# A change to a kernel

A Trainium2 kernel in raw Bass. Each change is traced through the code before it is run; then its result is given, and at the end why.

## The inputs

From the reference program:

~~~python
D_MODEL = 1024
BATCH = 1
SEQ = 512
DEPTH = 2
CHUNK = 64
N_A_LAYERS = DEPTH // 2
N_B_LAYERS = DEPTH - N_A_LAYERS
A_HEADS = 8
A_DQK = D_MODEL // 16
A_DV = D_MODEL // 8
A_QK = A_HEADS * A_DQK
A_V = A_HEADS * A_DV
A_IN = 2 * A_QK + 2 * A_V + 2 * A_HEADS
B_HEADS = 16
B_DH = D_MODEL // B_HEADS
B_DIM = B_HEADS * B_DH
LEFT_CHUNKS = 8
BAND = (LEFT_CHUNKS + 1) * CHUNK
MAX_REL = 256
N_REL = 2 * MAX_REL + 1
D_FF = -(-8 * D_MODEL // (3 * 256)) * 256
EPS = 1e-6
NEG_INIT = -1e30
DEPTH_2 = 1
HEAD_DIM = 64
DA_HEADS = 4
DA_QK = DA_HEADS * 2 * HEAD_DIM
DA_V = DA_HEADS * 2 * HEAD_DIM
NA_HEADS = 8
NA_W = NA_HEADS * HEAD_DIM
GRID_W = 64
NA_ROWS = 8
NA_COLS = 16
Q_BLOCK = 128
D_FF_2 = int(math.ceil(8 * D_MODEL / 3 / 256) * 256)
IN_COLS = 2 * DA_QK + DA_V + 3 * NA_W + 2 * D_MODEL
NEG = -1e30
_drawn_inputs = setup_inputs
def setup_inputs(seed=0):
    out = dict(first_inputs(seed))
    for name, value in second_inputs(seed + 1).items():
        if name != "x":
            out[name + "_2"] = value
    return out
def setup_inputs(seed=0):
    import zlib
    import numpy as np
    out = dict(_drawn_inputs(seed))
    spreads = {}
    factors = {'b_rel_bias': 3.807,
     'kv_norm_g': 3.245,
     'lambda_q1_2': 8.0,
     'subln_w_2': 3.631,
     'rpb_2': 4.007,
     'post_mix_w_2': 3.373,
     'pre_ffn_w_2': 3.435,
     'post_ffn_w_2': 4.84}
    for name, (base, spread) in spreads.items():
        noise = np.random.default_rng([zlib.crc32(name.encode()), seed]).standard_normal(out[name].shape)
        drawn = base * np.exp(spread * noise) if base else spread * noise
        out[name] = __import__('jax').numpy.asarray(drawn.astype(out[name].dtype))
    for name, factor in factors.items():
        out[name] = (out[name] * factor).astype(out[name].dtype)
    return out
~~~

## The kernel

This version passes the check below. Parts that the changes do not touch are left out, as marked.

~~~python
import math
from contextlib import ExitStack
import concourse.bass as bass
from concourse import mybir
F32 = mybir.dt.float32
F32R = mybir.dt.float32r
ACT = mybir.ActivationFunctionType
ALU = mybir.AluOpType
P = 128
S = 512
D = 1024
DT = D // P
TT = S // P
# ... lines 14 to 20 left out
HALVES = (12, 10)
DA_HEADS = 4
# ... lines 23 to 28 left out
SLOT = 8 * 256
# ... lines 30 to 40 left out
    st = {}
    def add(name, kind, blocks, kt=DT, squares=False):
        st[name] = Stage(name, kind, blocks, kt)
        st[name].squares = squares
# ... lines 45 to 77 left out
        x.b0, x.h0, x.r0, x.s0 = b, h, r, s
# ... lines 79 to 84 left out
        x.next = y
    return st
PIECES = (((4, 4, 4), (4, 4, 4)), ((4, 4, 2), (2, 4, 4)))
def weights_of(stage, i=0):
    if stage.kind == "rows":
        return PIECES[int(stage.name[5])][i // 3][i % 3] * 512
    return stage.kt * {"down": P, "residual": 512}.get(stage.kind, 256)
class Stream:
    def __init__(self, st, names, rate, own=False):
# ... lines 94 to 110 left out
        return next((s for s, e in enumerate(self.ended) if b in e), -1)
# ... lines 112 to 122 left out
C_STEPS, DA_STEPS = 4 * (DA_HEADS + NA_HEADS // 2), 4 * DA_HEADS
# ... lines 124 to 133 left out
def build(nc, x, a_w_in, a_b_gate, a_g_head, a_w_out, b_w_q, b_rel_bias, b_w_o, kv_norm_g, w_kv,
# ... lines 135 to 137 left out
    st = plan()
# ... lines 139 to 142 left out
    with ExitStack() as ctx:
        def sem(name):
            return ctx.enter_context(nc.semaphore(name))
        def sb(name, shape, dt=F32):
# ... lines 147 to 152 stand in the diff
        rowmax = sb("rowmax", [P, P])
        rowsum = sb("rowsum", [P, P])
        rowinv = sb("rowinv", [P, P])
        lam = sb("lam", [P, 8])
        rst = sb("rst", [P, TT, 8])
        xsq = sb("xsq", [P, TT])
        eps = sb("eps", [P, 2])
        stage = sb("stage", [P, 2, SLOT])
        wh = sb("wh", [P, 2, SLOT], F32R)
        wl = sb("wl", [P, 2, SLOT], F32R)
        res = sb("res", [P, DT, S])
        xh = sb("xh", [P, DT, S], F32R)
        xl = sb("xl", [P, DT, S], F32R)
        KB = 1024
        region_base = nc.sbuf_base
        sb("region", [P, 104 * KB // 4])
        def at(name, kb, shape, dt=F32):
            return nc.alloc_sbuf_tensor_at(name, shape, dt, offset=region_base + int(kb * KB))
# ... lines 171 to 173 left out
        acc = at("acc", 48, [P, TT, D])
# ... lines 175 to 177 left out
        gainb = at("gainb", 88, [P, D])
# ... lines 179 to 226 left out
        relb = at("relb", 40, [P, 2, 2, S])
        yh = at("yh", 0, [P, DT, S], F32R)
        yl = at("yl", 16, [P, DT, S], F32R)
# ... lines 230 to 235 stand in the diff
        yah = at("yah", 88, [P, 4, S], F32R)
        yal = at("yal", 96, [P, 4, S], F32R)
# ... lines 238 to 250 left out
        psum = ctx.enter_context(nc.psum_tensor("psum", [P, 8, S], F32))
        ext_dram = nc.dram_tensor("ext_scratch", [B_HEADS, EXT], F32, kind="Internal").ap()
        rp_dram = nc.dram_tensor("rp_scratch", [16, 5, NA_HEADS * 15, 16], F32, kind="Internal").ap()
        w_loaded = [sem("w_loaded0"), sem("w_loaded1")]
        w_hi, w_lo = sem("w_hi"), sem("w_lo")
        mm_done = sem("mm_done")
        half_done, half_out = sem("half_done"), sem("half_out")
        block_out = sem("block_out")
        n_hi, n_lo = sem("n_hi"), sem("n_lo")
        norm_sum = sem("norm_sum")
        norm_root, norm_rs, ss_zero = sem("norm_root"), sem("norm_rs"), sem("ss_zero")
        sq_src, tile_sq, ss_added = sem("sq_src"), sem("tile_sq"), sem("ss_added")
        tile_sq2, ss2_added, fin_step, fin_root, fin_res = (
            sem(n) for n in ("tile_sq2", "ss2_added", "fin_step", "fin_root", "fin_res"))
        rst_t, rst_ready, h_in = sem("rst_t"), sem("rst_ready"), sem("h_in")
        h_sig, h_act, h_full, h_hi, h_lo = sem("h_sig"), sem("h_act"), sem("h_full"), sem("h_hi"), sem("h_lo")
        m_in, m_sig, m_a, m_sum, m_hi, m_lo = (sem(n) for n in ("m_in", "m_sig", "m_a", "m_sum", "m_hi", "m_lo"))
        x_in = [sem(f"x_in{t}") for t in range(TT)]
        gain0_in, gain0_t, gain0_out = sem("gain0_in"), sem("gain0_t"), sem("gain0_out")
        gain_in, small_in, gate_in = sem("gain_in"), sem("small_in"), sem("gate_in")
        q0_in, q0_hi, q0_lo = sem("q0_in"), sem("q0_hi"), sem("q0_lo")
        x_sq, x_sq3, x_root, x_diag, x_rs = sem("x_sq"), sem("x_sq3"), sem("x_root"), sem("x_diag"), sem("x_rs")
        tab_in, tab_step, tab_out = sem("tab_in"), sem("tab_step"), sem("tab_out")
        relb_in, relb_ready = [sem("relb_in0"), sem("relb_in1")], sem("relb_ready")
        q_hi, q_lo = sem("q_hi"), sem("q_lo")
# ... lines 276 to 281 stand in the diff
        wg_hi, wg_lo, g_done, g_step, g_act = sem("wg_hi"), sem("wg_lo"), sem("g_done"), sem("g_step"), sem("g_act")
        gf_in, u_t, u_ready = sem("gf_in"), sem("u_t"), sem("u_ready")
        lam_step, lam_exp, lam_mm = sem("lam_step"), sem("lam_exp"), sem("lam_mm")
        o_step, o_ready = sem("o_step"), sem("o_ready")
        a_gm, a_s, a_d, a_mask, a_p = (sem(n) for n in ("a_gm", "a_s", "a_d", "a_mask", "a_p"))
        a_pv, a_abs, a_max, a_r, a_hs, a_sq, a_ss, a_ln, a_t, a_f, a_y, a_yt, a_hi, a_lo = (
            sem(n) for n in ("a_pv", "a_abs", "a_max", "a_r", "a_hs", "a_sq", "a_ss", "a_ln", "a_t", "a_f",
                             "a_y", "a_yt", "a_hi", "a_lo"))
        s_done, s_biased, s_exp, s_inv, s_prob = (sem(n) for n in ("s_done", "s_biased", "s_exp", "s_inv", "s_prob"))
        t_done, t_out, pv_done, y_hi, y_lo = (sem(n) for n in ("t_done", "t_out", "pv_done", "y_hi", "y_lo"))
        d_sq, d_ss, d_ln, d_rs, d_full, absd_ready, absd_scaled = (
            sem(n) for n in ("d_sq", "d_ss", "d_ln", "d_rs", "d_full", "absd_ready", "absd_scaled"))
        cs_done, cs_sq, cs_add, pm_sum, pm_root, pm_rs = (
            sem(n) for n in ("cs_done", "cs_sq", "cs_add", "pm_sum", "pm_root", "pm_rs"))
        xp_scaled, xp_res, xp_hi, xp_lo, xp_sq, xp_add, xp_zero, xp_sum, xp_root, xp_rs = (
            sem(n) for n in ("xp_scaled", "xp_res", "xp_hi", "xp_lo", "xp_sq", "xp_add", "xp_zero", "xp_sum",
                             "xp_root", "xp_rs"))
        rt_done, rt_out, row_done, row_in, row_sq, row_g, row_bias, row_ln, row_rs, ot_out, stored, gainb_in = (
            sem(n) for n in ("rt_done", "rt_out", "row_done", "row_in", "row_sq", "row_g", "row_bias", "row_ln",
                             "row_rs", "ot_out", "stored", "gainb_in"))
        EVENT = {"A_outB": 0, "down01": 1, "B_outB": 2, "down11": 3}
        SPLIT = {"x": (0, xh, xl, MIX0), "A_outB": (1, x2h, x2l, FFN0), "down01": (2, xh, xl, KVN),
                 "B_outB": (3, x2h, x2l, FFN1), "down11": (4, xh, xl, FINPRE)}
# ... lines 305 to 307 left out
        c_stream = Stream(st, c_names, C_RATE)
        def natural(tile):
            return tile.rearrange("p (r b c) -> p b r c", r=NA_ROWS, b=NCB)
# ... lines 311 to 316 stand in the diff
        OUT_W = [(wh[:, 0], wl[:, 0]), (w1h, w1l), (wh[:, 1], wl[:, 1]), (w3h, w3l)]
        OUT_ORDER = (0, 1, 2, 3, 0, 2, 1, 3)
        def part_bank(name, i):
# ... lines 320 to 334 left out
        def _(sp):
            def sources(name, i):
# ... lines 337 to 339 left out
                if s.kind == "up":
# ... lines 341 to 343 left out
                    c = HALVES[0] * P * int(name[3])
# ... lines 345 to 371 left out
            def load(s, name, j, par):
                b = s.b0 + 2 * j + par if s.blocks > 1 else s.b0
                if not isinstance(b, int) or b >= 2:
                    sp.wait_ge(w_lo, b - 1)
                if s.kind == "merge":
                    c = (b - s.b0) * P
                    for w, r, k in ((w_in[0][:, 4096:5120], 0, DT), (w_branch_a[0], DT, 4), (w_branch_b[0], DT + 4, 4)):
                        dst = stage[:, par, r * P:(r + k) * P].rearrange("p (k n) -> p k n", k=k)
                        sp.dma_start(dst, w[:, bass.ds(c, P)].rearrange("(k p) n -> p k n", p=P)
                                     ).then_inc(w_loaded[par], 16)
# ... lines 382 to 384 left out
                for a in range(2):
                    sp.dma_start(dst[:, a], src[a]).then_inc(w_loaded[par], 16)
# ... lines 387 to 478 left out
            sp.dma_start(out_t[:, TT - 1, S:D], result[:, TT - 1, S:D]).then_inc(stored, 16)
            sp.wait_ge(stored, 16 * (TT + 1))
        @block.gpsimd
        def _(pool):
            nc.gpsimd.memset(ones[:, :], 1.0).then_inc(const, 1)
# ... lines 484 to 486 left out
            nc.gpsimd.memset(eps[:, 0:1], D * EPS).then_inc(const, 1)
            nc.gpsimd.memset(eps[:, 1:2], A_DV * EPS).then_inc(const, 1)
            pool.wait_ge(const, 6)
            nc.gpsimd.affine_select(out=ident[:, :], in_=ones[:, :], compare_op=ALU.is_equal, fill=0.0,
# ... lines 491 to 508 left out
            pool.wait_ge(a_mask, A_HEADS * TT)
            for p in range(B_HEADS // 2):
                pool.wait_ge(relb_in[p % 2], 16 * (p // 2 + 1))
                nc.gpsimd.memset(relb[0:CHUNK, p % 2, :, 0:CHUNK], UP * NEG).then_inc(relb_ready, 1)
            pool.wait_ge(relb_ready, B_HEADS // 2)
            pool.wait_ge(mm_done, st["down11"].b0)
            nc.gpsimd.iota(absd[:, :], pattern=[[2, 896]], base=-768, channel_multiplier=-2,
# ... lines 516 to 522 stand in the diff
        @block.scalar
        def _(act):
            def split(pair, b, par, n, merges=0):
                act.wait_ge(w_loaded[par], (pair + 1) * 32 + merges * 16)
                if not isinstance(b, int) or b >= 2:
                    act.wait_ge(mm_done, b - 1)
                nc.scalar.copy(wh[:, par, 0:n], stage[:, par, 0:n]).then_inc(w_hi, 1)
# ... lines 530 to 533 left out
            def outputs(name, b, i, par):
# ... lines 535 to 537 left out
                for a in range(2 if two else 1):
# ... lines 539 to 542 left out
                    if not isinstance(used, int) or used > 0:
                        act.wait_ge(ss_added, used)
                    if name == "down11" and (not isinstance(t, int) or t >= 2):
# ... lines 546 to 548 left out
                    if name == "down01":
# ... lines 550 to 552 left out
                    if name == "down11":
                        nc.scalar.activation(work[:, 2 + par:3 + par, :], tile, ACT.Square,
                                             scale=gains[:, bass.ds(t + FINAL, 1)]).then_inc(tile_sq2, 1)
            def epilogue(name, b, i, par):
                s = st[name]
                if s.kind == "up":
# ... lines 559 to 562 left out
                    nc.scalar.copy(hidh[:, bass.ds(i, 1), :], work[:, 2 + par:3 + par, :]).then_inc(h_hi, 1)
                elif s.squares:
                    outputs(name, b, i, par)
            def merge_epilogue(j, par):
# ... lines 567 to 572 left out
                nc.scalar.copy(mgh[:, bass.ds(j, 1), :], work[:, 2 * par + 1:2 * par + 2, :]).then_inc(m_hi, 1)
            def merges_before(s, j):
                if s.kind == "merge":
                    return j + 1
                return st["C_merge"].blocks // 2 if s.b0 > st["C_merge"].b0 else 0
            def linear(name, norm=None, begun=False, between=None):
# ... lines 579 to 585 stand in the diff
                def finish(j, par):
                    if s.kind == "merge":
                        merge_epilogue(2 * j + par, par)
# ... lines 589 to 599 left out
                    step(1, 1)
                    between(1)
                run_pairs(nc.scalar, s, step, 2 if between else 1)
# ... lines 603 to 608 stand in the diff
            def split_half(name, j):
                b = st[name].b0 + j
                act.wait_ge(w_loaded[j], (b // 2 + 1) * 32)
                act.wait_ge(mm_done, st[name].b0 - 2)
                nc.scalar.copy(out_hi[name][:, j, :], stage[:, j, 0:1024]).then_inc(w_hi, 1)
            def out_and_up(name, up, root_of):
                o, u = st[name], st[up]
                def split_up(j):
                    act.wait_ge(w_loaded[j], (u.b0 // 2 + 1) * 32)
                    act.wait_ge(mm_done, o.b0 - 1 + j)
                    nc.scalar.copy(wh[:, j, 0:SLOT], stage[:, j, 0:SLOT]).then_inc(w_hi, 1)
# ... lines 620 to 630 left out
                split(u.b0 // 2 + 1, u.b0 + 2, 0, SLOT)
                epilogue(up, u.b0, 0, 0)
            def split_of(b):
# ... lines 634 to 637 left out
                split(b // 2, b, b % 2, weights_of(s), merges_before(s, (b - s.b0) // 2))
# ... lines 639 to 656 left out
            def attention_a():
                split_of(1)
                act.wait_ge(gain_t, 1)
                nc.scalar.copy(gains[:, DT:NGAIN], psum[:, 6, DT:NGAIN]).then_inc(gain_out, 1)
                act.wait_ge(lam_step, 2)
                nc.scalar.activation(lam[0:1, 2:4], lam[0:1, 0:2], ACT.Exp).then_inc(lam_exp, 1)
                act.wait_ge(g_step, 2)
                act.dma_start(gf[:, :], gi[A_HEADS:2 * A_HEADS, :]).then_inc(gf_in, 16)
                split_of(2)
# ... lines 666 to 671 stand in the diff
                nc.scalar.activation(lf[:, :], lf[:, :], ACT.Ln, bias=1.0).then_inc(g_act, 1)
                split_of(3)
                act.wait_ge(g_step, 9)
                nc.scalar.copy(gmx[:, :], gm[:, :]).then_inc(g_act, 1)
                act.wait_ge(u_t, 1)
                turned = psum[:, 6, 0:2 * TT * A_HEADS].rearrange("p (w t h) -> p w t h", w=2, t=TT)
                nc.scalar.copy(ut[:, :, :], turned[:, 0]).then_inc(u_ready, 1)
# ... lines 679 to 723 left out
            def attention_b():
# ... lines 725 to 732 left out
                for s in range(B_STEPS + 2):
# ... lines 734 to 742 left out
                    if 0 <= u < B_STEPS:
                        p, qt = divmod(u, TT)
# ... lines 745 to 811 left out
            def mixer_out():
# ... lines 813 to 850 left out
                def split_ahead(b):
                    act.wait_ge(w_loaded[b % 2], ((up20 + b) // 2 + 1) * 32 + merges * 16)
                    act.wait_ge(mm_done, cout + b + 1)
                    nc.scalar.copy(wh[:, b % 2, 0:SLOT], stage[:, b % 2, 0:SLOT]).then_inc(w_hi, 1)
# ... lines 855 to 877 left out
            def rows_of_rs(n):
                act.wait_ge(rst_t, n)
                nc.scalar.copy(rst[:, :, :], psum[:, TURN_BANK[n], 0:TT * 8].rearrange("p (t h) -> p t h", t=TT)).then_inc(rst_ready, 1)
            def attention_c():
# ... lines 882 to 892 left out
                for s in range(C_STEPS + 2):
# ... lines 894 to 901 left out
                    head = n - 1
                    if 0 <= head < DA_HEADS and part == 2:
                        act.wait_ge(d_ss, head + 1)
                        nc.scalar.activation(ss[:, :], psum[:, 6, :], ACT.Ln, bias=eps[:, 1:2]).then_inc(d_ln, 1)
                        act.wait_ge(d_ln, head + 1)
                        nc.scalar.activation(ss[:, :], ss[:, :], ACT.Exp, scale=-0.5).then_inc(d_rs, 1)
                    if 0 <= head < DA_HEADS and part == 3:
                        act.wait_ge(d_full, head + 1)
                        nc.scalar.copy(yah[:, head, :], yaw[:, head, :]).then_inc(y_hi, 1)
                    u = s - 1
                    if 0 <= u < C_STEPS:
                        qt = u % TT
                        if qt == 0 and u:
                            act.wait_ge(pv_done, C_HEAD0 + u // TT)
                        for a in range(1 if u < DA_STEPS else 2):
                            act.wait_ge(t_done, c_turns(u) + a + 1)
                            k0, k1 = key_tiles(u)
                            nc.scalar.copy(bpt[:, a, k0:k1, qt * P:(qt + 1) * P],
                                           psum[:, 6, 0:width(u)].rearrange("p (k q) -> p k q", q=P)).then_inc(t_out, 1)
                    if part == 1 and head >= 0:
# ... lines 922 to 927 stand in the diff
                    for b in c_stream.splits(s):
                        split_of(b)
                nc.scalar.preload_act_table(ACT.Sigmoid)
# ... lines 931 to 948 left out
            def tile_copy(t):
                act.wait_ge(xt_done, t + 1)
                nc.scalar.copy(res[:, t, :], psum[:, 2 + t % 5, :]).then_inc(xt_out, 1)
            act.wait_ge(gain0_t, 1)
            nc.scalar.activation(gains[:, 0:DT], psum[:, 7, 0:DT], ACT.Identity, scale=math.sqrt(D)).then_inc(gain0_out, 1)
# ... lines 954 to 958 left out
            nc.scalar.copy(wh[:, 0, 0:512], stage[:, 0, 0:512]).then_inc(q0_hi, 1)
# ... lines 960 to 962 left out
            nc.scalar.copy(wgh[:, :, :], wg[:, :, :]).then_inc(wg_hi, 1)
            act.wait_ge(w_loaded[0], 32)
            nc.scalar.copy(wh[:, 0, 512:SLOT], stage[:, 0, 512:SLOT]).then_inc(w_hi, 1)
# ... lines 966 to 981 left out
        def _(dve):
            vec = nc.vector
            def split(b, par, n):
                dve.wait_ge(w_hi, b + 1)
                vec.tensor_tensor(wl[:, par, 0:n], stage[:, par, 0:n], wh[:, par, 0:n].bitcast(F32),
                                  ALU.subtract).then_inc(w_lo, 1)
            def add_square(event, t, buf):
# ... lines 989 to 992 left out
                vec.tensor_tensor(ss[:, :], ss[:, :], work[:, buf, :], ALU.add).then_inc(ss_added, 1)
# ... lines 994 to 1080 left out
            def merge_epilogue(b, j, par):
# ... lines 1082 to 1092 left out
                vec.tensor_tensor(mgl[:, bass.ds(j, 1), :], total.unsqueeze(1),
                                  mgh[:, bass.ds(j, 1), :].bitcast(F32), ALU.subtract).then_inc(m_lo, 1)
            def split_out(b):
                dve.wait_ge(w_hi, cout + b + 1)
                hi, lo = OUT_W[b]
                vec.tensor_tensor(lo[:, 0:SLOT], stage[:, b % 2, 0:SLOT], hi[:, 0:SLOT].bitcast(F32),
                                  ALU.subtract).then_inc(w_lo, 1)
            def mixer_out():
# ... lines 1101 to 1150 left out
                split(up20, 0, SLOT)
                halves(5)
                tiles(0, 4, 7)
                split(up20 + 1, 1, SLOT)
# ... lines 1155 to 1159 left out
                split(up20 + 2, 0, SLOT)
                vec.memset(ss[:, :], 0.0).then_inc(ss_zero, 1)
                dve.wait_ge(xp_rs, 2)
                epilogue("up20", up20, 0, 0)
# ... lines 1164 to 1170 stand in the diff
                def finish(j, par):
                    b = s.b0 + 2 * j + par
                    if s.kind == "merge":
# ... lines 1174 to 1180 left out
                    step(0, 0)
                    step(0, 1)
                run_pairs(vec, s, step, 1)
# ... lines 1184 to 1189 stand in the diff
            def split_half(name, j):
                dve.wait_ge(w_hi, st[name].b0 + j + 1)
                vec.tensor_tensor(out_lo[name][:, j, :], stage[:, j, 0:1024], out_hi[name][:, j, :].bitcast(F32),
                                  ALU.subtract).then_inc(w_lo, 1)
            def out_and_up(name, up, norm_of):
                o, u = st[name], st[up]
                split(u.b0, 0, SLOT)
                for i in range(4):
                    if i == 1:
                        split(u.b0 + 1, 1, SLOT)
# ... lines 1200 to 1202 left out
                    else:
                        dve.wait_ge(mm_done, o.b0 + i // 2 + 1)
# ... lines 1205 to 1208 left out
                split(u.b0 + 2, 0, SLOT)
                epilogue(up, u.b0, 0, 0)
            def split_of(b):
# ... lines 1212 to 1215 left out
                split(b, b % 2, weights_of(s))
# ... lines 1217 to 1219 left out
            def gate_finish(b):
# ... lines 1221 to 1223 left out
                vec.scalar_tensor_tensor(out=z, in0=z, scalar=0.0, in1=otmp[:, :, :].rearrange("p t n -> p (t n)"),
                                         op0=ALU.min, op1=ALU.subtract).then_inc(o_ready, 1)
            def attention_a():
# ... lines 1227 to 1241 left out
                vec.tensor_scalar(gains[:, DT:GHEAD], gains[:, DT:GHEAD], math.sqrt(D), None, ALU.mult).then_inc(gain_ready, 1)
# ... lines 1243 to 1250 left out
                vec.tensor_tensor(lam[0:1, 4:5], lam[0:1, 3:4], lam[0:1, 2:3], ALU.subtract).then_inc(lam_step, 1)
# ... lines 1252 to 1333 left out
            def attention_b():
# ... lines 1335 to 1340 left out
                for s in range(B_STEPS + 3):
                    p, qt = divmod(s, TT)
# ... lines 1343 to 1354 left out
                    if qt == 2 and p >= 1:
                        dve.wait_ge(y_hi, p)
                        vec.tensor_tensor(yl[:, p - 1, :], psum[:, 7, :], yh[:, p - 1, :].bitcast(F32),
                                          ALU.subtract).then_inc(y_lo, 1)
# ... lines 1359 to 1371 left out
            def norm_scale(k):
                dve.wait_ge(norm_root, k)
                vec.reciprocal(rs[:, :], rs[:, :]).then_inc(norm_rs, 1)
                if k != 4:
                    vec.memset(ss[:, :], 0.0).then_inc(ss_zero, 1)
# ... lines 1377 to 1393 left out
            def rows(name):
                s, half = st[name], int(name[5])
                def row_ready(c, t):
                    if t < TT - 1:
                        dve.wait_ge(row_done, 3 * (2 * half + c) + t + 1)
# ... lines 1399 to 1404 stand in the diff
                        vec.scalar_tensor_tensor(out=result[:, t, c], in0=acc[:, t, c], scalar=rowrs[:, 1, t:t + 1],
                                                 in1=result[:, t, c], op0=ALU.mult, op1=ALU.add).then_inc(ot_out, 1)
                for i in range(s.blocks):
                    b = s.b0 + i + 1
                    if i + 1 < s.blocks:
                        split(b, b % 2, weights_of(s, i + 1))
                    elif s.next:
                        split(b, b % 2, weights_of(s.next))
                    if half == 1 and i == 4:
                        dve.wait_ge(row_sq, TT)
                        vec.tensor_scalar(rowrs[:, 0, :], rowsq[:, 0, :], 1.0 / D, EPS, ALU.mult, ALU.add
# ... lines 1416 to 1420 left out
                    for t in range(TT):
                        piece, ps = acc[:, t, c * S:(c + 1) * S], psum[:, bank + t, :]
                        row_ready(c, t)
                        if half == 0:
                            last = vec.tensor_copy(piece, ps)
                        else:
                            if t == 0:
                                dve.wait_ge(block_out, st["down20"].b0 + 6)
                            last = vec.tensor_tensor(piece, piece, ps, ALU.add).then_inc(row_in, 1)
# ... lines 1430 to 1452 left out
            def attention_c():
# ... lines 1454 to 1464 left out
                for s in range(C_STEPS + 3):
                    n, qt = divmod(s, TT)
                    head = n - 1
                    if s < C_STEPS:
                        if s < DA_STEPS:
                            dve.wait_ge(absd_scaled, n + 1)
                        elif qt == 0:
                            dve.wait_ge(rpt_in[n % 2], 256 * ((n - DA_HEADS) // 2 + 1))
# ... lines 1473 to 1491 left out
                    if qt == 3 and 0 <= head < DA_HEADS:
                        dve.wait_ge(d_rs, head + 1)
# ... lines 1494 to 1496 left out
                    if qt == 0 and 1 <= head <= DA_HEADS:
                        dve.wait_ge(y_hi, C_HEAD0 + head)
                        vec.tensor_tensor(yal[:, head - 1, :], yaw[:, head - 1, :],
                                          yah[:, head - 1, :].bitcast(F32), ALU.subtract).then_inc(y_lo, 1)
                    if qt == 2 and head >= DA_HEADS:
                        dve.wait_ge(y_hi, C_HEAD0 + head + 1)
                        vec.tensor_tensor(natural(ybl[:, head - DA_HEADS, :]), by_block(psum[:, 7, :], True),
                                          natural(ybh[:, head - DA_HEADS, :].bitcast(F32)),
                                          ALU.subtract).then_inc(y_lo, 1)
# ... lines 1506 to 1510 left out
                    if s == DA_STEPS + 2:
                        dve.wait_ge(pv_done, C_HEAD0 + DA_HEADS)
                        vec.memset(bpt[:, :, 1, 3 * P:4 * P], 0.0).then_inc(pt_zero, 1)
                    if s < C_STEPS:
# ... lines 1515 to 1525 left out
                                                     in1=rows[0], op0=ALU.mult, op1=ALU.add).then_inc(s_prob, 1)
                        else:
# ... lines 1528 to 1533 stand in the diff
            def squares_of(t):
                dve.wait_ge(x_in[t], 16)
# ... lines 1536 to 1544 left out
            vec.tensor_tensor(wl[:, 0, 0:512], stage[:, 0, 0:512], wh[:, 0, 0:512].bitcast(F32),
                              ALU.subtract).then_inc(q0_lo, 1)
            tile_lo(1)
            dve.wait_ge(wg_hi, 1)
            vec.tensor_tensor(wgl[:, :, :], wg[:, :, :], wgh[:, :, :].bitcast(F32), ALU.subtract).then_inc(wg_lo, 1)
            dve.wait_ge(w_hi, 1)
            vec.tensor_tensor(wl[:, 0, 512:SLOT], stage[:, 0, 512:SLOT], wh[:, 0, 512:SLOT].bitcast(F32),
                              ALU.subtract).then_inc(w_lo, 1)
# ... lines 1553 to 1579 left out
        def _(pe):
            mm = nc.tensor.matmul
# ... lines 1582 to 1607 left out
            def out_of(b):
                if isinstance(b, int) and 0 <= b - st["up21"].b0 < 2:
                    return st["down20"].b0 + 3
                return b - 1
            def multiply(name, b, par, first, bank=None):
                s = st[name]
                pe.wait_ge(w_lo, b + 1)
                if bank is None:
                    bank = 2 * par
                    if not isinstance(b, int) or b >= 2:
                        pe.wait_ge(block_out, out_of(b))
                if first:
                    sem_, count = ready(name)
# ... lines 1621 to 1626 stand in the diff
                        for k in range(kt):
                            if first and t == 0:
                                pe.wait_ge(sem_, count + k + 1)
                            last = three(o, inh[:, k, t * P:(t + 1) * P], inl[:, k, t * P:(t + 1) * P],
                                         whp[:, k * 256:(k + 1) * 256], wlp[:, k * 256:(k + 1) * 256],
                                         k == 0, k == kt - 1)
                elif s.kind == "down":
                    for k in range(kt):
                        if first:
                            pe.wait_ge(sem_, count + k + 1)
                        last = three(psum[:, 2 * par, :], whp[:, k * P:(k + 1) * P], wlp[:, k * P:(k + 1) * P],
                                     inh[:, k, :], inl[:, k, :], k == 0, k == kt - 1)
                else:
                    order = [(a, k) for k in range(kt) for a in range(2)] if first else [
                        (a, k) for a in range(2) for k in range(kt)]
                    for a, k in order:
# ... lines 1643 to 1645 left out
                        last = three(psum[:, 2 * par + a, :], whp[:, c:c + P], wlp[:, c:c + P],
                                     inh[:, k, :], inl[:, k, :], k == 0, k == kt - 1)
                last.then_inc(mm_done, 1)
            def unit(s, i, u):
                b = s.b0 + i
                par = b % 2
                if u == 0:
                    pe.wait_ge(w_lo, b + 1)
                    pe.wait_ge(block_out, b - 1)
                inh, inl = inputs(s.name)
                whp, wlp = wh[:, par], wl[:, par]
# ... lines 1657 to 1670 left out
                if u == s.units - 1:
                    last.then_inc(mm_done, 1)
# ... lines 1673 to 1675 left out
            def attention_a():
                for k in range(DT):
# ... lines 1678 to 1682 left out
                    if k == 2:
                        pe.wait_ge(w_lo, 1)
# ... lines 1685 to 1688 left out
                    if k == DT - 1:
                        last.then_inc(mm_done, 1)
# ... lines 1691 to 1768 left out
            def attention_b():
# ... lines 1770 to 1775 left out
                for s in range(B_STEPS + 2):
                    p, qt = divmod(s, TT)
# ... lines 1778 to 1811 left out
            def attention_c():
# ... lines 1813 to 1819 left out
                for s in range(C_STEPS + 2):
                    n, qt = divmod(s, TT)
                    head = n - 1
                    if s < C_STEPS:
                        if qt == 0 and n % 2 == 0:
# ... lines 1825 to 1829 left out
                        for a in range(2):
                            rows = slice(DH * a, DH * a + DH)
                            mm(psum[:, 4 + a, 0:width(s)], t[rows, n % 4, qt * P:(qt + 1) * P],
                               t[rows, 4 + n % 4, k0 * P:k1 * P], start=True, stop=True).then_inc(s_done, 1)
                    if head >= 0 and qt == 1:
                        pe.wait_ge(t_out, c_turns(TT * n))
                        pe.wait_ge(y_lo, C_HEAD0 + head)
                        if head < DA_HEADS:
                            pe.wait_ge(block_out, st[f"C_va{head // 2}"].b0 + 1)
                        else:
                            pe.wait_ge(v_in, 512 * ((head - DA_HEADS) // 2 + 1))
                        if head < DA_HEADS:
                            for k in range(TT):
                                last = mm(psum[:, 7, :], cva[:, k, head * P:(head + 1) * P], bpt[:, 0, k, :],
                                          start=(k == 0), stop=(k == TT - 1))
                        else:
                            if head == DA_HEADS:
                                pe.wait_ge(pt_zero, 1)
                            for k, q0, q1 in ((1, 0, 4), (2, 1, 4), (0, 0, 2), (3, 2, 4)):
                                for a in range(2):
                                    c = (head - DA_HEADS) * P + DH * a
                                    last = mm(psum[DH * a:DH * a + DH, 7, q0 * P:q1 * P], cvb[:, k, c:c + DH],
# ... lines 1852 to 1860 stand in the diff
                    if summing:
                        units_of(c_stream, s, 1, 3)
                    for a in range(2):
                        if 0 <= u < C_STEPS and (a == 0 or u >= DA_STEPS):
# ... lines 1865 to 1867 left out
                            if a == 0 and summing:
                                pe.wait_ge(d_ln, head + 1)
# ... lines 1870 to 1881 left out
            def merge(b, par, first=False):
                pe.wait_ge(w_lo, b + 1)
                pe.wait_ge(block_out, b - 1)
                k = 0
                for bank, inh, inl, kt in ((0, xh, xl, DT), (1, yah, yal, 4), (2, ybh, ybl, 4)):
                    if first and bank == 2:
                        pe.wait_ge(block_out, b)
                        pe.wait_ge(y_lo, C_HEAD0 + DA_HEADS + NA_HEADS // 2)
# ... lines 1890 to 1893 left out
                last.then_inc(mm_done, 1)
            def out_and_up(name, up, norm):
# ... lines 1896 to 1900 left out
                def quarter(i):
                    j = i // 2
                    if i % 2 == 0:
                        pe.wait_ge(w_lo, o.b0 + j + 1)
# ... lines 1905 to 1915 left out
                    last.then_inc(mm_done if i % 2 else half_done, 1)
                def pair(m, b):
                    if m == 0:
                        pe.wait_ge(w_lo, u.b0 + b + 1)
# ... lines 1920 to 1926 left out
                    if m == 3:
                        last.then_inc(mm_done, 1)
# ... lines 1929 to 1957 left out
            def norm_total(k):
# ... lines 1959 to 1962 left out
                mm(psum[:, 4, :], ones[:, :], ss[:, :], start=True, stop=True).then_inc(norm_sum, 1)
            def mixer_out():
# ... lines 1965 to 1973 left out
                def half_up(b, h, a, ks=range(DT)):
                    for k in ks:
                        if b == 0 and (h == 1 or a == 0):
                            pe.wait_ge(xp_lo, 8 * h + k + 1)
                        c = (a * DT + k) * P
                        last = three(psum[:, 2 * b + a, HALF[h]], wh[:, b, c:c + P], wl[:, b, c:c + P],
                                     xh[:, k, HALF[h]], xl[:, k, HALF[h]], k == 0, k == DT - 1)
                    return last
                for h in range(8):
                    if h < 4:
                        pe.wait_ge(w_lo, cout + h + 1)
# ... lines 1985 to 2000 left out
                    if h == 4:
                        half_product(4, 1, range(4))
                        pe.wait_ge(cs_add, 8)
                        mm(psum[:, 4, HALF[0]], ones[:, :], ss[:, HALF[0]], start=True, stop=True).then_inc(pm_sum, 1)
                    half_product(h, 1, range(4 if h == 4 else 0, DT)).then_inc(cs_done if h < 4 else mm_done, 1)
                for b in range(2):
                    pe.wait_ge(w_lo, up20 + b + 1)
# ... lines 2008 to 2019 stand in the diff
                last.then_inc(mm_done, 1)
                half_up(1, 1, 0, range(2))
                pe.wait_ge(xp_add, 16)
                mm(psum[:, 7, HALF[1]], ones[:, :], ssx[:, HALF[1]], start=True, stop=True).then_inc(xp_sum, 1)
                half_up(1, 1, 0, range(2, DT))
                half_up(1, 1, 1).then_inc(mm_done, 1)
# ... lines 2026 to 2059 left out
            def rows(name):
                s, half = st[name], int(name[5])
                sem_, count = ready(name)
                for i in range(s.blocks):
                    c, m = divmod(i, 3)
                    par, bank, k0, kn = (s.b0 + i) % 2, TT * ((half + c) % 2), sum(PIECES[half][c][:m]), PIECES[half][c][m]
                    pe.wait_ge(w_lo, s.b0 + i + 1)
# ... lines 2067 to 2071 left out
                    if m < 2:
# ... lines 2073 to 2081 left out
                        last.then_inc(mm_done, 1)
                    else:
                        if c == 0:
                            pe.wait_ge(sem_, count + s.kt)
                        for t in range(TT):
                            for kk in range(kn):
                                last = product(kk, t)
                            last.then_inc(row_done if t < TT - 1 else mm_done, 1)
# ... lines 2090 to 2147 left out
~~~

## The check

Each version is built for the chip and then run in the instruction-level simulator with its race detector on. The run must end, and the outputs must be finite and agree with the reference within bounds. A version can fail by a data race, a semaphore race, a deadlock, NaN or inf, wrong values, a read of memory that it has not written, or a refusal by the build. The simulator fills memory that was never written with NaN and refuses most reads of bytes that still belong to an earlier tile.

## Change 1, to the kernel above

~~~diff
--- before.py
+++ after.py
@@ -147,6 +147,7 @@
             return ctx.enter_context(nc.sbuf_tensor(name, shape, dt))
         ident = sb("ident", [P, P])
         ones = sb("ones", [P, P])
+        ones_r = sb("ones_r", [P, P], F32R)
         gains = sb("gains", [P, NGAIN + DT])
         ss = sb("ss", [P, S])
         rs = sb("rs", [P, S])
@@ -230,6 +231,10 @@
         cva = at("cva", 16, [P, TT, 512])
         qkb = at("qkb", 24, [P, DT, S])
         cvn = at("cvn", 82, [P, TT, 256])
+        ssh = at("ssh", 86, [P, S], F32R)
+        ssl = at("ssl", 62, [P, S], F32R)
+        ownh = at("ownh", 50, [P, HALVES[1] * P], F32R)
+        ownl = at("ownl", 55, [P, HALVES[1] * P], F32R)
         cvb = at("cvb", 40, [P, TT, 512])
         absd = at("absd", 56, [P, 896])
         rpt = at("rpt", 72, [P, 2, 2, 5, P])
@@ -276,6 +281,7 @@
         rpt_in = [sem("rpt_in0"), sem("rpt_in1")]
         rp_out = sem("rp_out")
         v_in, pt_zero = sem("v_in"), sem("pt_zero")
+        ones_ready, d_hi, d_lo = sem("ones_ready"), sem("d_hi"), sem("d_lo")
         const = sem("const")
         gain_t, gain_out, gain_ready = sem("gain_t"), sem("gain_out"), sem("gain_ready")
         xt_done, xt_out = sem("xt_done"), sem("xt_out")
@@ -311,6 +317,7 @@
         def by_block(tile, turned=False):
             v = tile.rearrange("p (b r c) -> p b r c", r=NA_ROWS, b=NCB)
             return v[:, :, ::-1, ::-1] if turned else v
+        OWN = ("down01", "down11")
         TURN_BANK = {1: 6, 2: 4}
         HALF = [slice(0, S // 2), slice(S // 2, S)]
         cout, up20 = st["C_out"].b0, st["up20"].b0
@@ -516,7 +523,7 @@
                            allow_small_or_imprecise_dtypes=True).then_inc(absd_ready, 1)
             pool.wait_ge(gainb_in, 16)
             for c in range(2):
-                for t in range(TT):
+                for t in range(TT - c):
                     piece = acc[:, t, c * S:(c + 1) * S]
                     pool.wait_ge(row_sq, TT * c + t + 1)
                     nc.gpsimd.tensor_tensor(piece, piece, gainb[:, c * S:(c + 1) * S], ALU.mult).then_inc(row_g, 1)
@@ -579,7 +586,8 @@
                 s = st[name]
                 def step(j, par):
                     b = s.b0 + 2 * j + par
-                    split(s.b0 // 2 + j + par, b + 1, 1 - par, weights_of(s), merges_before(s, j + par))
+                    if not (name in OWN and isinstance(j, int) and j == par == 0):
+                        split(s.b0 // 2 + j + par, b + 1, 1 - par, weights_of(s), merges_before(s, j + par))
                     if norm and isinstance(j, int) and j == par == 0:
                         norm()
                     finish(j, par)
@@ -603,6 +611,9 @@
                 step(last, 0)
                 if s.next:
                     split(s.next.b0 // 2, s.next.b0, 0, weights_of(s.next), merges_before(s.next, 0))
+                if s.next and s.next.name in OWN:
+                    act.wait_ge(w_loaded[1], (s.next.b0 // 2 + 1) * 32)
+                    nc.scalar.copy(ownh[:, :], stage[:, 1, 0:HALVES[1] * P]).then_inc(w_hi, 1)
                 if name == "C_merge":
                     split_out(1)
                 finish(last, 1)
@@ -666,6 +677,7 @@
                 nc.scalar.preload_act_table_set(LN_EXP)
                 act.wait_ge(const, 9)
                 nc.scalar.copy(selr[:, :, :], sel[:, :, :]).then_inc(g_act, 1)
+                nc.scalar.copy(ones_r[:, :], ones[:, :]).then_inc(ones_ready, 1)
                 act.wait_ge(g_step, 3)
                 nc.scalar.activation(lf[:, :], lf[:, :], ACT.Exp, scale=-1.0).then_inc(g_act, 1)
                 act.wait_ge(g_act, 2)
@@ -922,6 +934,8 @@
                         act.wait_ge(pv_done, C_HEAD0 + head + 1)
                         if head < DA_HEADS:
                             nc.scalar.activation(ss[:, :], psum[:, 7, :], ACT.Square).then_inc(d_sq, 1)
+                            act.wait_ge(d_sq, head + 1)
+                            nc.scalar.copy(ssh[:, :], ss[:, :]).then_inc(d_hi, 1)
                         else:
                             nc.scalar.copy(natural(ybh[:, head - DA_HEADS, :]),
                                            by_block(psum[:, 7, :], True)).then_inc(y_hi, 1)
@@ -1164,7 +1178,8 @@
             def linear(name, norm=None, begun=False):
                 s = st[name]
                 def step(j, par):
-                    split(s.b0 + 2 * j + par + 1, 1 - par, weights_of(s))
+                    if not (name in OWN and isinstance(j, int) and j == par == 0):
+                        split(s.b0 + 2 * j + par + 1, 1 - par, weights_of(s))
                     if norm and isinstance(j, int) and j == par == 0:
                         norm()
                     finish(j, par)
@@ -1184,6 +1199,10 @@
                 step(last, 0)
                 if s.next:
                     split(s.next.b0, 0, weights_of(s.next))
+                if s.next and s.next.name in OWN:
+                    dve.wait_ge(w_hi, s.next.b0 + 2)
+                    vec.tensor_tensor(ownl[:, :], stage[:, 1, 0:HALVES[1] * P], ownh[:, :].bitcast(F32), ALU.subtract
+                                      ).then_inc(w_lo, 1)
                 if name == "C_merge":
                     split_out(1)
                 finish(last, 1)
@@ -1399,6 +1418,11 @@
                     else:
                         dve.wait_ge(mm_done, s.b0 + 3 * c + 3)
                 def to_output(t):
+                    if t == TT - 1:
+                        piece = acc[:, t, S:D]
+                        dve.wait_ge(row_sq, TT + t + 1)
+                        dve.wait_ge(row_g, TT + t)
+                        vec.tensor_tensor(piece, piece, gainb[:, S:D], ALU.mult).then_inc(row_g, 1)
                     dve.wait_ge(row_rs, t + 1)
                     dve.wait_ge(row_g, TT + t + 1)
                     for c in (slice(0, S), slice(S, D)) if t == TT - 1 else (slice(0, D),):
@@ -1528,6 +1552,9 @@
                             for a in range(2):
                                 vec.tensor_scalar(rows[a], rows[a], rowinv[:, g + a:g + a + 1], None,
                                                   ALU.mult).then_inc(s_prob, 1)
+                    if qt == 1 and 0 <= head < DA_HEADS:
+                        dve.wait_ge(d_hi, head + 1)
+                        vec.tensor_tensor(ssl[:, :], ss[:, :], ssh[:, :].bitcast(F32), ALU.subtract).then_inc(d_lo, 1)
                 vec.memset(ss[:, :], 0.0).then_inc(ss_zero, 1)
                 linear("C_merge")
             vec.memset(ss[:, :], 0.0).then_inc(ss_zero, 1)
@@ -1621,6 +1648,8 @@
                 inh, inl = inputs(name)
                 kt = s.kt
                 whp, wlp = wh[:, par], wl[:, par]
+                if name in OWN and isinstance(b, int) and b == s.b0 + 1:
+                    whp, wlp = ownh, ownl
                 if s.kind in ("tokens", "gate"):
                     for t in range(TT):
                         o = psum[:, bank + t // 2, 256 * (t % 2):256 * (t % 2) + 256]
@@ -1852,9 +1881,11 @@
                                               bpt[:, a, k, q0 * P:q1 * P], start=(k == 1), stop=(k == 3))
                         last.then_inc(pv_done, 1)
                     if 0 <= head < DA_HEADS and qt == 2:
-                        pe.wait_ge(d_sq, head + 1)
+                        pe.wait_ge(ones_ready, 1)
+                        pe.wait_ge(d_lo, head + 1)
                         pe.wait_ge(t_out, c_turns(s - 1))
-                        mm(psum[:, 6, :], ones[:, :], ss[:, :], start=True, stop=True).then_inc(d_ss, 1)
+                        mm(psum[:, 6, :], ones_r[:, :], ssl[:, :], start=True, stop=False)
+                        mm(psum[:, 6, :], ones_r[:, :], ssh[:, :], start=False, stop=True).then_inc(d_ss, 1)
                     units_of(c_stream, s, 0, 3)
                     u = s - 1
                     summing = 0 <= head < DA_HEADS and qt == 2
@@ -2008,12 +2039,13 @@
                     pe.wait_ge(cs_sq, 14 + 2 * b)
                     half_up(b, 0, 0)
                     if b == 0:
+                        half_up(0, 0, 1, range(3))
                         pe.wait_ge(cs_add, 16)
                         mm(psum[:, 5, HALF[1]], ones[:, :], ss[:, HALF[1]], start=True, stop=True).then_inc(pm_sum, 1)
                     else:
                         pe.wait_ge(xp_add, 8)
                         mm(psum[:, 6, HALF[0]], ones[:, :], ssx[:, HALF[0]], start=True, stop=True).then_inc(xp_sum, 1)
-                    half_up(b, 0, 1)
+                    half_up(b, 0, 1, range(0 if b else 3, DT))
                 for k in range(DT):
                     for a in range(2):
                         last = half_up(0, 1, a, (k,))
~~~

### Trace

1. Hunks in order.
- `ones_r` [P,P] F32R is added.
- Region views: `ssh` at 86, `ssl` at 62, `ownh` at 50, `ownl` at 55.
- Semaphores `ones_ready`, `d_hi`, `d_lo` are added.
- `OWN = ("down01", "down11")`.
- Pool's gain loop becomes `range(TT - c)`.
- ACT `linear` skips the split in step (0,0) for OWN stages. At the end of the preceding stage ACT copies `stage[:, 1]` to `ownh`.
- ACT fills `ones_r` and, in `attention_c`, `ssh`.
- DVE `linear` mirrors this with `ownl`. `to_output` multiplies the last half row itself. DVE writes `ssl`.
- PE: `multiply` takes `ownh`/`ownl` for block b0+1. The head sum uses two F32R matmuls into bank 6. In `mixer_out`, three k steps on bank 1 move before the ones-matmul.

2. Sizes. `ownh` is 10 * 128 * 4 = 5120 bytes, 50 to 55 KiB. `ownl` is 55 to 60 KiB. `ssh` and `ssl` are 2 KiB each: 86 to 88 and 62 to 64. Printed neighbours are `cvn` 82 to 86, `yah` from 88, `cvb` 40 to 48, `acc` 48 to 64, `rpt` 72 to 82, and `absd` at 56 with 896 * 4 = 3584 bytes, so 56 to 59.5 KiB. `ssh` touches neither `cvn` nor `yah`. `ownl` contains `absd` whole, and `acc` covers both own tiles and `ssl`. These overlaps need lifetimes.

3. Block counting. In `split`, block b waits `mm_done >= b - 1` because block b-2 held the same `wh` slot. Block b therefore finishes at `mm_done = b + 1`, and `mm_done >= b0` means every block up to b0-1 is done.

4. Does the skipped split keep the counts? Let b0 be the first block of an OWN stage. At the end of the preceding up stage ACT splits b0 (`w_hi` = b0+1), then waits `w_loaded[1] >= (b0 // 2 + 1) * 32` and copies `ownh` (`w_hi` = b0+2). SP loads block b0+1 after `sp.wait_ge(w_lo, b - 1)`, which is `w_lo >= b0`, reached by the split of block b0-1 in `step(last, 0)`. DVE waits `w_hi >= b0+2`, writes `ownl`, and `w_lo` becomes b0+2. Step (0,0) then skips, and step (0,1) splits b0+2 into slot 0 after `mm_done >= b0+1`. Counts agree and there is no cycle.

5. Does PE pick the right tile? For block b0+1, `pe.wait_ge(w_lo, b + 1)` is `w_lo >= b0+2`, so both own halves are written before they are read. The layout is `whp[:, k * P:(k + 1) * P]` for ten k, which fits 1280 columns. The driver that peels PE's first pair is not printed; the ACT and DVE skips need the same peeling.

6. Is `ownl` free from its write until block b0+1 ends? First OWN stage, `down01`: Pool's `absd` is not yet written at that point, since Pool first passes the `relb_ready` loop of attention B, which reaches its total only in the second layer. `acc` is used by `rows`, later still. No printed writer hits `down01`.

7. Second OWN stage, `down11`. Pool runs:
`pool.wait_ge(relb_ready, B_HEADS // 2)`
`pool.wait_ge(mm_done, st["down11"].b0)`
`nc.gpsimd.iota(absd[:, :], pattern=[[2, 896]], ...`
With b0 = `st["down11"].b0`, the iota may start once block b0-1 has completed. PE has then only begun block b0. Block b0+1, the reader of `ownl`, completes at `mm_done = b0+2`. Before the change only `wh`/`wl`, outside the region, were read as weights there.

8. Is there another order between them? Pool's two waits directly before the iota cover `relb_ready` (attention B, long past) and `mm_done` at b0. Neither depends on PE's block b0+1. In the other direction, PE before block b0+1 waits `w_lo`, `block_out` and its hidden input's semaphore; the printed waits name no Pool semaphore. The iota's increment, `absd_ready`, belongs to attention C's table. Nor does DVE's `ownl` write wait on Pool: it waits `w_hi`. The iota writes 56 to 59.5 KiB, columns 256 to 1151 of `ownl`, which are k = 2 to 8 of the low weights.

9. Timing makes it real: block b0 of `down11` has ten k steps of three products each, and the iota is released at its start. The iota's write likely lands after `ownl` is written and before block b0+1 reads it, so the low parts would become integers from about -768 upwards, minus twice the partition. Values would be wrong too, but the unordered Pool write against the PE read comes first.

10. Head sum. ACT squares to `ss`, waits `d_sq`, copies `ssh`, increments `d_hi`. DVE at qt 1 waits `d_hi >= head+1`, writes `ssl`, increments `d_lo`. PE at qt 2 waits `d_lo`. ACT's Ln overwrites `ss` only after `d_ss`, which follows. The next head's writes of `ssh` and `ssl` come after that `d_ss` through `d_ln`. F32R operands match on both sides, and start/stop flags form one group in bank 6. Who else holds 62 to 64 KiB then is not printed apart from `acc`.

11. Row gain. Pool gives four increments for c=0 and three for c=1, total 7. DVE at t=3 waits `row_g >= 7`, multiplies, raises it to 8, then waits 8. The `row_sq >= 8` wait covers ACT's read of that piece. This closes with no second incrementer active.

12. `mixer_out`: `half_up(0, 0, 1, range(3))` starts bank 1 at k=0 and `range(3, DT)` ends it; the ones-matmul between uses bank 5. The `xp_lo` waits for all k were met in `half_up(b, 0, 0)`. `ones_r` is copied after `const >= 9` and PE waits `ones_ready`. Both are sound.

13. Weighing. Only step 7 is a fault, and it holds on every schedule because no wait orders the iota against `ownl` in `down11`. Wrong values would be its consequence. The forecast is a data race between Pool's `absd` iota and the write and read of `ownl`.

Verdict before the run: it fails with a data race (chance of passing: 4 in 100).

### Result

The version failed with a data race.

~~~text
RaceCondition: Single-core race (core 0)
WRITE(absd_118) without proper synchronization with prior op WRITE(ownl_116) which is DVE instruction #787, but this WRITE is only synchronized with DVE instructions through #780.
Prior Instruction I-4861 : DVE TensorTensor wait:S[w_hi]>=106 out=[dt.float32r@ownl_116_set:[[1280, 128], [1, 1280]]] in=[dt.float32@stage_set+2048:[[4096, 128], [1, 1280]], dt.float32@ownh_115_set:[[1280, 128], [1, 1280]]] op=AluOpType.subtract  update:S[w_lo]++1
Current Instruction I-1049 :  PL Iota wait:S[mm_done]>=104 out=[dt.float32@absd_118_set:[[896, 128], [1, 896]]] pattern=[[2, 896]] base=-768 channel_multiplier=-2  update:S[absd_ready]++1
~~~

## Trying a fix

Step 7 found this fault. In the message, Pool's iota of `absd` waits for `mm_done` 104, the first block of `down11`, while DVE #787, after `w_hi` 106, writes `ownl`. The iota must follow block 105, the tile's last reader, which raises `mm_done` to 106.

~~~diff
--- before.py
+++ after.py
@@ -519,5 +519,5 @@
                 nc.gpsimd.memset(relb[0:CHUNK, p % 2, :, 0:CHUNK], UP * NEG).then_inc(relb_ready, 1)
             pool.wait_ge(relb_ready, B_HEADS // 2)
-            pool.wait_ge(mm_done, st["down11"].b0)
+            pool.wait_ge(mm_done, st["down11"].b0 + 2)
             nc.gpsimd.iota(absd[:, :], pattern=[[2, 896]], base=-768, channel_multiplier=-2,
                            allow_small_or_imprecise_dtypes=True).then_inc(absd_ready, 1)
~~~

At `mm_done` 106 PE has finished block 105, which itself waited for `w_lo` 106, so both the DVE write and the PE read of `ownl` precede the iota. No printed wait inside `down11` needs Pool, so the later start should close no cycle. The remaining risk is a second overlap of `ownh`, `ssh` or `ssl` with a tile or load in left-out lines, which the race stopped the run from reaching; it weighs less than the direct cure. Chance of passing: 82 in 100.

The patched version passed the check.

The run confirms that waiting two blocks longer orders Pool's iota behind the `ownl` write and read, and the check found no second fault behind the race; the patched version was not run on a chip. The patch cures the fault and keeps all of the change. It gives up the iota's overlap with the first two blocks of `down11`, 104 and 105; the count of 104 is reached when block 103 ends, before either has finished.

## Why change 1 failed

A wait on a block count covers what the counted blocks used and nothing that a later block still needs. Before the change, `down11` took all its weights from `wh`/`wl`, outside the region, so the shorter wait was enough.

The Trainium skill's architecture overview states that engines run independently and meet only through semaphores, so a chip is exposed too: the iota could replace low weights before PE reads them.

The trace in hindsight. Steps 7 and 8 decided it: they found that the iota's wait at b0 does not cover the use of `ownl` in block b0+1. Step 13 named the write of `ownl` as well.

Step 9 is false where it says "the unordered Pool write against the PE read comes first": the message names the iota's write against DVE's write of `ownl`. The recount of columns 256 to 1151, k = 2 to 8, in step 8 holds.

The pass of the patched version settles for the checker the doubts in step 5 (the unprinted peeling of PE's first pair) and step 10 (who else holds 62 to 64 KiB). Both rested on left-out lines.

To carry over. When a new tile is laid over an older one in a hand-placed region, find every access of the older tile and check that the waits order it either before the new tile's first write or after its last use, in each stage that uses the new tile; here a block-count wait that was enough before the change was two blocks early.
